# A change to a kernel

A Trainium2 kernel in raw Bass. Each change is traced through the code before it is run; then its result is given, and at the end why.

## The inputs

From the reference program:

~~~python
D_MODEL = 1024
BATCH = 1
SEQ = 512
DEPTH = 2
CHUNK = 64
N_META = 16
N_MIXERS = 2
D_FF = 4 * D_MODEL
EPS = 1e-6
M_HEADS = 8
M_DQK = D_MODEL // (2 * M_HEADS)
M_DV = D_MODEL // M_HEADS
M_QK = M_HEADS * M_DQK
M_V = M_HEADS * M_DV
M_IN = 2 * M_QK + 2 * M_V + 2 * M_HEADS
M_CHUNK = 64
A_HEADS = 8
A_DH = D_MODEL // (2 * A_HEADS)
A_DV = 2 * A_DH
Q_BLOCK = 128
SUBLN_EPS = 1e-5
N_MLSTM = (DEPTH + 1) // 2
N_DIFF = DEPTH // 2
kernel_name = "hybrid_mlstm_diffattn_stream_encoder"
_drawn_inputs = setup_inputs
def setup_inputs(seed: int = 0) -> dict:
    key = jax.random.key(seed)
    ks = jax.random.split(key, 16)
    nrm = jax.random.normal
    f32 = jnp.float32
    x = nrm(ks[0], (BATCH, SEQ, D_MODEL), f32)
    meta_tokens = nrm(ks[1], (N_META, D_MODEL), f32)
    norm_gains = 1.0 + 0.02 * nrm(ks[2], (DEPTH, 2, D_MODEL), f32)
    mlstm_w_in = nrm(ks[3], (N_MLSTM, D_MODEL, M_IN), f32) * D_MODEL ** -0.5
    ig_bias = 0.1 * nrm(ks[4], (N_MLSTM, M_HEADS), f32)
    fg_bias = jnp.linspace(3.0, 6.0, M_HEADS, dtype=f32)[None, :] + 0.1 * nrm(ks[5], (N_MLSTM, M_HEADS), f32)
    mlstm_b_gate = jnp.concatenate([ig_bias, fg_bias], axis=-1)
    mlstm_head_gain = 1.0 + 0.02 * nrm(ks[6], (N_MLSTM, M_V), f32)
    mlstm_w_out = nrm(ks[7], (N_MLSTM, M_V, D_MODEL), f32) * M_V ** -0.5
    diff_w_in = nrm(ks[8], (N_DIFF, D_MODEL, 3 * D_MODEL), f32) * D_MODEL ** -0.5
    diff_lambda = 0.1 * nrm(ks[9], (N_DIFF, 4, A_DH), f32)
    diff_head_gain = 1.0 + 0.02 * nrm(ks[10], (N_DIFF, A_HEADS * A_DV), f32)
    diff_w_out = nrm(ks[11], (N_DIFF, A_HEADS * A_DV, D_MODEL), f32) * (A_HEADS * A_DV) ** -0.5
    mlp_w_up = nrm(ks[12], (DEPTH, D_MODEL, D_FF), f32) * D_MODEL ** -0.5
    mlp_w_down = nrm(ks[13], (DEPTH, D_FF, D_MODEL), f32) * D_FF ** -0.5
    final_gain = 1.0 + 0.02 * nrm(ks[14], (D_MODEL,), f32)
    return {"x": x, "meta_tokens": meta_tokens, "norm_gains": norm_gains,
            "mlstm_w_in": mlstm_w_in, "mlstm_b_gate": mlstm_b_gate,
            "mlstm_head_gain": mlstm_head_gain, "mlstm_w_out": mlstm_w_out,
            "diff_w_in": diff_w_in, "diff_lambda": diff_lambda,
            "diff_head_gain": diff_head_gain, "diff_w_out": diff_w_out,
            "mlp_w_up": mlp_w_up, "mlp_w_down": mlp_w_down, "final_gain": final_gain}
def setup_inputs(seed=0):
    import zlib
    import numpy as np
    out = dict(_drawn_inputs(seed))
    spreads = {}
    factors = {'mlstm_head_gain': 5.08, 'diff_lambda': 8.0, 'diff_head_gain': 7.245, 'final_gain': 2.853}
    for name, (base, spread) in spreads.items():
        noise = np.random.default_rng([zlib.crc32(name.encode()), seed]).standard_normal(out[name].shape)
        drawn = base * np.exp(spread * noise) if base else spread * noise
        out[name] = __import__('jax').numpy.asarray(drawn.astype(out[name].dtype))
    for name, factor in factors.items():
        out[name] = (out[name] * factor).astype(out[name].dtype)
    return out
~~~

## The kernel

This version passes the check below. Parts that the changes do not touch are left out, as marked.

~~~python
from contextlib import ExitStack
import math
import concourse.bass as bass
from concourse import mybir
ALU = mybir.AluOpType
ACT = mybir.ActivationFunctionType
AX = mybir.AxisListType
F32 = mybir.dt.float32
F32R = mybir.dt.float32r
BF16 = mybir.dt.bfloat16
ds = bass.ds
P = 128
# ... lines 13 to 15 left out
T = NMETA + X
HALF = T // 2
CB = D // P
FF = 4096
GROUPS = FF // D
HEADS = 8
# ... lines 22 to 56 left out
SLOT = {"A11": 0, "A12": 1, "S2": 2, "S3": 3, "S1": 4, "S4": 5, "A22": 6}
# ... lines 58 to 63 left out
ALL = [(0, HALF), (HALF, HALF)]
# ... lines 65 to 67 left out
QSPLIT = 256
PIECES = [(0, 0, 256, B_S0, 0), (1, 128, 256, B_S0, 256),
# ... lines 70 to 72 left out
DCOL = [sum(q[2] - q[1] for q in PIECES[:n]) for n in range(len(PIECES) + 1)]
DW = DCOL[-1]
D_FULL = DCOL[-2]
# ... lines 76 to 96 left out
def exists(h):
    return not isinstance(h, int) or 0 <= h < HEADS
def program(nc, a, out):
    with ExitStack() as ctx:
# ... lines 101 to 125 left out
        tbuf = new("tbuf", [P, T])
        abuf_at = cursor[0]
        abuf = new("abuf", [P, T])
        acc = new("acc", [P, T])
        rb = new("rb", [P, T])
        ident = new("ident", [P, P])
        ones_r = new("ones_r", [P, P], F32R)
        ones = ones_r[:, :].bitcast(F32)
# ... lines 134 to 137 left out
        bias_i = new("bias_i", [HEADS, 1])
        bias_f = new("bias_f", [64, 1])
# ... lines 140 to 150 left out
        qkf, vf0, nf = (place(n, [P, T], F32, w0, limit) for n in ("qkf", "vf0", "nf"))
        sqh, sql = (place(n, [P, T], F32R, w0, limit) for n in ("sqh", "sql"))
        dmat = place("dmat", [P, DW], F32, w0, limit)
# ... lines 154 to 158 left out
        ks, qhs, qls, vh, vl, of, mbc, nmbc = (
# ... lines 160 to 170 left out
        for half, at in ((0, r0), (1, w0)):
# ... lines 172 to 178 left out
        t1 = place("t1", [P, HALF], F32, w0, limit)
# ... lines 180 to 182 left out
        gx, gabs, gexp, gln, glf, gone = (place(n, [64, T], F32, w0, a_end)
                                          for n in ("gx", "gabs", "gexp", "gln", "glf", "gone"))
        gi, gb, gu, gm, gnm = (place(n, [HEADS, T], F32, w0, a_end) for n in ("gi", "gb", "gu", "gm", "gnm"))
# ... lines 186 to 221 left out
        ps = ctx.enter_context(nc.psum_tensor("ps", [P, 8, 512], F32))
        gate_rows = nc.dram_tensor("gate_rows", [2 * HEADS, T], F32).ap()
        def sem(name):
            return ctx.enter_context(nc.semaphore(name))
        def sems(names):
            return [sem(n) for n in names.split()]
        raw_in = [sem(f"raw_in{i}") for i in range(RAW)]
        mrow_in = [sem(f"mrow_in{i}") for i in range(2)]
        nrow_in = [sem(f"nrow_in{i}") for i in range(2)]
        small_in, gains_in, more_in, meta_come, lamv_in, m_sent, nm_sent, out_sent = sems("small_in gains_in more_in meta_come lamv_in m_sent nm_sent out_sent")
        ones_made, consts, ident_made, gain_t, gain_rd, gw_zero, gwh_done, gw_ready = sems(
            "ones_made consts ident_made gain_t gain_rd gw_zero gwh_done gw_ready")
        x_t, hx_rd, meta_t0, hm_rd, ym_made, ym_hi, ym_lo = sems("x_t hx_rd meta_t0 hm_rd ym_made ym_hi ym_lo")
        split_hi, split_lo, unit_done, evac = sems("split_hi split_lo unit_done evac")
        h_ready, yh_done, y_ready, sq_done, acc_done, sum_done, ln_done, rb_ready = sems(
            "h_ready yh_done y_ready sq_done acc_done sum_done ln_done rb_ready")
        sqa_done, ah_done, a_ready = sems("sqa_done ah_done a_ready")
# ... lines 239 to 245 stand in the diff
            "stack_hi stack_lo v_t dexp dready emn_done")
        s_done, p_ready, pv_done, den_done, num_rd, den_sq, x_rd, ssq_done, t_rd = sems(
            "s_done p_ready pv_done den_done num_rd den_sq x_rd ssq_done t_rd")
        dsum_first, dsum_done, dsh_done, dsl_done = sems("dsum_first dsum_done dsh_done dsl_done")
        lsig, w_done, hln_done, e_done, rs_rd, z_mul, zh_rd, z_ready = sems(
            "lsig w_done hln_done e_done rs_rd z_mul zh_rd z_ready")
# ... lines 252 to 254 left out
        qhi_done, qlo_done, khi_done, klo_done, v_t1, vt_rd1, meta_t, meta_rd = sems(
            "qhi_done qlo_done khi_done klo_done v_t1 vt_rd1 meta_t meta_rd")
        pv_done1, pv_sq1, pv_rd1, ssq_done1, hln_done1, rs_rd1, z_mul1, zh_rd1 = sems(
# ... lines 258 to 261 left out
        rden_rd, e1_rd, attn_rd, at_t, at_rd, atl_rd = sems("rden_rd e1_rd attn_rd at_t at_rd atl_rd")
        mask_base, mask_half, mask_made, qm_done, vtl_rd1, metal_rd, vm_rd1, vm_dup, meta_dup = sems(
            "mask_base mask_half mask_made qm_done vtl_rd1 metal_rd vm_rd1 vm_dup meta_dup")
        lam_dve, lam_act = sems("lam_dve lam_act")
        hg_done, fsum, fln, frs, fmul_act, fmul_dve = sems("hg_done fsum fln frs fmul_act fmul_dve")
# ... lines 267 to 271 left out
        def halves(t):
            return t.rearrange("p (s n) -> p s n", s=2)
# ... lines 274 to 305 left out
        def _(sp):
# ... lines 307 to 312 left out
            sp.dma_start(bias_i[:, :], bg[0:HEADS, :]).then_inc(small_in, 16)
            sp.dma_start(bias_f[FG_ROW:FG_ROW + HEADS, :], bg[HEADS:2 * HEADS, :]).then_inc(small_in, 16)
            load_x(1)
            def load(slot, src, split=None):
                if split is not None:
                    sp.wait_ge(split_lo, split)
                sp.dma_start(raw[:, slot, :, :], src).then_inc(raw_in[slot], 16)
            def load_unit(slot, src, split):
                sp.wait_ge(split_lo, split)
# ... lines 322 to 325 left out
            def head0(h, split):
                for j in range(3):
                    if split is not None:
                        sp.wait_ge(split_lo, split + j)
# ... lines 330 to 376 left out
        def _(pool):
            nc.gpsimd.memset(ones, 1.0).then_inc(ones_made, 1)
            pool.wait_ge(ones_made, 1)
            nc.gpsimd.affine_select(out=ident[:, :], in_=ones, compare_op=ALU.is_equal, fill=0.0, base=0,
                                    pattern=[[-1, P]], channel_multiplier=1).then_inc(ident_made, 1)
            nc.gpsimd.memset(gwh[:, :, :].bitcast(F32), 0.0).then_inc(gw_zero, 1)
            nc.gpsimd.memset(gwl[:, :, :].bitcast(F32), 0.0).then_inc(gw_zero, 1)
            nc.gpsimd.memset(eps_d[:, :], EPS).then_inc(consts, 1)
            nc.gpsimd.memset(eps_s[:, :], SUBLN_EPS).then_inc(consts, 1)
            nc.gpsimd.memset(head_mean[:, :].bitcast(F32), 1.0 / P).then_inc(consts, 1)
            pool.wait_ge(consts, 3)
# ... lines 388 to 405 stand in the diff
                pool.dma_start(nmbc[p][:, :], gate_rows[ds(n + HEADS, 1), :].broadcast_to([P, T])).then_inc(nrow_in[p], 16)
            def step0(hd, par, pair):
# ... lines 408 to 414 stand in the diff
                        blk = dmat[0:w, c0:c0 + w]
                        last = nc.gpsimd.affine_select(out=blk, in_=blk, compare_op=ALU.is_ge, fill=0.0, base=0,
                                                       pattern=[[1, w]], channel_multiplier=-1)
# ... lines 418 to 423 stand in the diff
            for hd in range(-2, HEADS):
                step0(hd, hd % 2, hd // 2)
            pool.wait_ge(z_ready, HEADS)
            pool.dma_start(lamv[:, :, :], a["diff_lambda"][0:1].broadcast_to([P, 4, DQK])).then_inc(lamv_in, 16)
            pool.wait_ge(m_done, DONE[PAIRS - 5, "A22"])
# ... lines 429 to 452 left out
            with pool.Fori(0, HEADS - 1) as i:
                pool.wait_ge(sq_hi1, i + 1)
                nc.gpsimd.tensor_tensor(sql1[:, :], abuf[:, NMETA:T], sqh1[:, :].bitcast(F32),
                                        ALU.subtract).then_inc(sq_lo1, 1)
        @block.scalar
        def _(act):
            def copy(o, i, scale=1.0):
                return nc.scalar.activation(o, i, ACT.Copy, scale=scale)
            def split(u, k, layer):
                if k % 2 == 0:
                    o = u - (U_OUT0, U_OUT1)[layer]
                    act.wait_ge(raw_in[k // 2], 32 * layer + 16 + 16 * (o == 6) if k == 2 else 16 * layer + 16)
                wait(act, unit_done, u - RING + 1)
                copy(wh[:, k, :, :], raw[:, k // 2, :, P * (k % 2):P * (k % 2) + P]).then_inc(split_hi, 1)
            def split_unit(u, j, layer, head):
                act.wait_ge(unit_in[j], head * 16 + (CAME[layer][j] + 1) * 16)
                if layer == 0 and j == 0:
                    act.wait_ge(half_in, head * 16 + 16)
                wait(act, unit_done, u - 2)
                copy(wh[:, j, :, :], raw[:, j // 2, :, P * (j % 2):P * (j % 2) + P]).then_inc(split_hi, 1)
            def norm_prep(n, b, spans):
                t0 = spans[0][0]
                copy(yh[:, b, t0:T], h[:, b, t0:T], gains[:, 8 * n + b:8 * n + b + 1]).then_inc(yh_done, 1)
                act.wait_ge(acc_done, 8 * n + b)
                nc.scalar.activation(abuf[:, t0:T], h[:, b, t0:T], ACT.Square).then_inc(sq_done, 1)
            def norm_factor(n, spans, bank=B_SUM):
                act.wait_ge(sum_done, n + 1)
                src = ps[:, bank:bank + 2, 0:HALF] if len(spans) == 2 else ps[:, bank, 0:X]
                nc.scalar.activation(tokens(rb[:, :], spans), src, ACT.Ln, bias=eps_d[:, 0:1], scale=1.0 / D).then_inc(ln_done, 1)
                act.wait_ge(ln_done, n + 1)
                nc.scalar.activation(tokens(rb[:, :], spans), tokens(rb[:, :], spans), ACT.Exp, scale=-0.5).then_inc(rb_ready, 1)
# ... lines 484 to 493 left out
            for c in range(CB):
# ... lines 495 to 498 left out
                    copy(yh[:, :, 0:NMETA], ym[:, :, :]).then_inc(ym_hi, 1)
                wait(act, acc_done, c - 1)
                nc.scalar.activation((tbuf if c % 2 else abuf)[:, :], h[:, c, :], ACT.Square).then_inc(sq_done, 1)
                if c in (0, 2):
                    split_unit(c // 2, c // 2, 0, 0)
# ... lines 504 to 521 stand in the diff
                act.wait_ge(nrow_in[1 - par], pair * 16 + 16 * (par + 1))
                nc.scalar.activation(nmbc[1 - par][:, :], nmbc[1 - par][:, :], ACT.Exp, scale=2.0).then_inc(emn_done, 1)
            def step0(hd, par, pair):
                n1, nxt = hd + 1, exists(hd + 1)
                first = isinstance(hd, int) and hd < 0
                if exists(hd):
                    wait(act, pv_done, hd)
                    for n, (c0, c1) in enumerate(P_CUTS):
                        act.wait_ge(p_done, hd * len(P_CUTS) + (n + 1))
                        rows = 16 if c0 == D_FULL else P
                        copy(phi[0:rows, c0:c1], dmat[0:rows, c0:c1]).then_inc(ph_done, 1)
                if nxt and not first:
                    split_unit(n1 * 3 + 2, 2, 0, n1)
# ... lines 535 to 537 left out
                if exists(hd):
                    act.wait_ge(evac, hd * 3 + 3)
                    wait(act, w_done, hd)
                    nc.scalar.activation(tbuf[:, :], of[par][:, :], ACT.Abs).then_inc(lsig, 1)
                    act.wait_ge(lsig, hd * 3 + 1)
                    nc.scalar.activation(tbuf[:, :], tbuf[:, :], ACT.Exp, scale=-1.0).then_inc(lsig, 1)
                    act.wait_ge(lsig, hd * 3 + 2)
                    nc.scalar.activation(tbuf[:, :], tbuf[:, :], ACT.Ln, bias=1.0).then_inc(lsig, 1)
                if nxt:
                    act.wait_ge(evac, n1 * 3 + 1)
                    wait(act, s_done, hd)
                    copy(ks[1 - par][0:64, :], qkf[64:128, :])
# ... lines 550 to 555 stand in the diff
                        copy(gains[:, 32:56], ps[:, B_SUM, 64:88]).then_inc(ucol_rd, 1)
                if exists(hd):
                    act.wait_ge(pv_done, hd + 1)
                    wait(act, z_ready, hd)
                    wait(act, ssq_done, hd)
                    for b, t0, t1 in ((B_ND, 0, QSPLIT), (B_ND + 1, QSPLIT, T)):
                        copy(nf[:, t0:t1], ps[:, b, 0:t1 - t0], gains[:, ds(hd + 32, 1)])
                        last = nc.scalar.activation(abuf[:, t0:t1], ps[:, b, 0:t1 - t0], ACT.Square)
# ... lines 564 to 566 left out
                if nxt and not first:
                    decays(n1, par, pair)
                if exists(hd):
                    act.wait_ge(den_done, hd + 1)
                    nc.scalar.activation(acc[:, 0:QSPLIT], ps[:, B_ND, 0:QSPLIT], ACT.Square)
                    nc.scalar.activation(acc[:, QSPLIT:T], ps[:, B_ND + 1, 0:T - QSPLIT], ACT.Square).then_inc(den_sq, 1)
# ... lines 573 to 583 stand in the diff
                    if not nxt:
                        split(U_OUT0 + 3, 3, 0)
                    act.wait_ge(e_done, hd + 1)
                    nc.scalar.activation(acc[:, :], acc[:, :], ACT.Exp).then_inc(rs_rd, 1)
                if nxt:
                    act.wait_ge(v_t, n1 + 1)
                    wait(act, pv_done, hd)
# ... lines 591 to 599 stand in the diff
                    copy(ah[:, ds(hd, 1), :].rearrange("p o t -> p (o t)"), nf[:, :]).then_inc(zh_rd, 1)
            heads_loop(act, 1, step0, tail=0)
            def plain_hi(layer, i, m):
                act.wait_ge(m_raw[i % 2], 16 * (PAIRS // 2 * layer + i // 2 + 1))
                if i >= 2:
                    act.wait_ge(m_done, layer * N_DONE + last_plain_use(i, m))
# ... lines 606 to 608 left out
            def out_product(layer, base, n, spans):
                for k in range(8):
                    if k < 4:
                        split(base + k + 4, k, layer)
                    elif k < 6:
# ... lines 614 to 618 left out
            def mlp(layer, spans):
# ... lines 620 to 622 left out
                def form_hi(i, group):
                    act.wait_ge(s_made, 4 * (ranks + RANK[i] - 1) + (3 if group == "S23" else 4))
                    act.wait_ge(m_done, items + last_use(i, "S3" if group == "S23" else "S4"))
                    rows = slice(8, 16) if group == "S23" else slice(16, 24)
                    copy(hi[1 - i % 2][:, rows, :], lof[1 - i % 2][:, rows, :]).then_inc(m_hi, 1)
# ... lines 628 to 634 left out
                def snap(i):
                    act.wait_ge(m_done, items + DONE[i, "A11"])
                    wait(act, c_done, 7 * (ranks + RANK[i] - 1) - 7 + SUMS["U2"])
                    copy(t1[:, 0:w], ps[:, bank_of(i, "A11"), 0:w]).then_inc(t1_done, 1)
# ... lines 639 to 652 left out
                def last_down(i, m):
# ... lines 654 to 657 left out
                    else:
                        wait(act, acc_done, 32 + k)
                        nc.scalar.activation(abuf[:, NMETA:T], h[:, k, NMETA:T], ACT.Square).then_inc(sq_done, 1)
# ... lines 661 to 717 left out
            nc.scalar.activation(lam[:, 2:4], lam[:, 0:2], ACT.Exp).then_inc(lam_act, 1)
# ... lines 719 to 747 left out
            def step1(hd, par, pair):
# ... lines 749 to 776 left out
                if exists(hd - 1):
# ... lines 778 to 781 left out
                    wait(act, z_ready, hd + (HEADS - 1))
# ... lines 783 to 785 left out
                if exists(n1):
                    act.wait_ge(evac, n1 * 3 + (U_IN1 + 1))
# ... lines 788 to 804 left out
                if exists(n1):
                    act.wait_ge(evac, n1 * 3 + (U_IN1 + 2))
# ... lines 807 to 813 left out
                if exists(hd - 1):
                    act.wait_ge(ssq_done1, hd)
                    nc.scalar.activation(acc[:, NMETA:T], ps[:, B_PV1, :], ACT.Ln, bias=eps_s[:, 0:1]).then_inc(hln_done1, 1)
                    act.wait_ge(hln_done1, hd)
                    nc.scalar.activation(acc[:, NMETA:T], acc[:, NMETA:T], ACT.Exp, scale=-0.5).then_inc(rs_rd1, 1)
# ... lines 819 to 826 left out
            nc.scalar.activation(lam[:, 0:4], ps[:, 0, 0:4], ACT.Ln, bias=eps_d[:, 0:1], scale=1.0 / D).then_inc(fln, 1)
            act.wait_ge(fln, 1)
            nc.scalar.activation(lam[:, 0:4], lam[:, 0:4], ACT.Exp, scale=-0.5).then_inc(frs, 1)
# ... lines 830 to 834 left out
        def _(dve):
            V = nc.vector
            def split(u, k):
                dve.wait_ge(split_hi, u + 1)
                V.tensor_tensor(wl[:, k, :, :], raw[:, k // 2, :, P * (k % 2):P * (k % 2) + P],
                                wh[:, k, :, :].bitcast(F32), ALU.subtract).then_inc(split_lo, 1)
            def norm_prep(n, b, spans):
                t0 = spans[0][0]
                dve.wait_ge(yh_done, 8 * n + b + 1)
                V.scalar_tensor_tensor(yl[:, b, t0:T], h[:, b, t0:T], gains[:, 8 * n + b:8 * n + b + 1],
                                       yh[:, b, t0:T].bitcast(F32), ALU.mult, ALU.subtract).then_inc(y_ready, 1)
                dve.wait_ge(sq_done, 8 * n + b + 1)
                if b == 0:
                    V.tensor_copy(acc[:, t0:T], abuf[:, t0:T]).then_inc(acc_done, 1)
                else:
                    dve.wait_ge(acc_done, 8 * n + b)
                    V.tensor_tensor(acc[:, t0:T], acc[:, t0:T], abuf[:, t0:T], ALU.add).then_inc(acc_done, 1)
            def scaled(u, k, spans, dest, src=None):
                dve.wait_ge(unit_done, u + 1)
                V.tensor_tensor(tokens(dest, spans), src or banks(k, spans), tokens(rb[:, :], spans), ALU.mult).then_inc(evac, 1)
# ... lines 855 to 862 left out
            V.tensor_tensor(ym[:, :, :], h[:, :, 0:NMETA],
                            gains[:, 0:CB].rearrange("p (c o) -> p c o", o=1).broadcast_to([P, CB, NMETA]),
                            ALU.mult).then_inc(ym_made, 1)
# ... lines 866 to 869 left out
            V.tensor_copy(gwh[:, :, FG_ROW:FG_ROW + HEADS], graw[:, :, HEADS:2 * HEADS]).then_inc(gwh_done, 1)
            dve.wait_ge(gwh_done, 1)
            V.tensor_tensor(gwl[:, :, 0:HEADS], graw[:, :, 0:HEADS], gwh[:, :, 0:HEADS].bitcast(F32), ALU.subtract)
            V.tensor_tensor(gwl[:, :, FG_ROW:FG_ROW + HEADS], graw[:, :, HEADS:2 * HEADS],
                            gwh[:, :, FG_ROW:FG_ROW + HEADS].bitcast(F32), ALU.subtract).then_inc(gw_ready, 1)
            dve.wait_ge(ym_hi, 1)
            V.tensor_tensor(yl[:, :, 0:NMETA], ym[:, :, :], yh[:, :, 0:NMETA].bitcast(F32), ALU.subtract).then_inc(ym_lo, 1)
            def low(c):
                dve.wait_ge(yh_done, c + 1)
                V.scalar_tensor_tensor(yl[:, c, NMETA:T], ps[:, 4 + c % 2, :], gains[:, c:c + 1], yh[:, c, NMETA:T].bitcast(F32),
                                       ALU.mult, ALU.subtract).then_inc(y_ready, 1)
            for c in range(0, CB, 2):
                low(c)
                low(c + 1)
                if c in (0, 4):
                    split(c // 4, c // 4)
# ... lines 886 to 913 stand in the diff
            def column_sums(hd):
                d = dsum
                at = lambda n: dmat[:, DCOL[n]:DCOL[n + 1]]
                wait(dve, den_done, hd)
                V.tensor_tensor(d[:, 128:256], dmat[:, 128:256], at(1), ALU.add)
                V.tensor_copy(d[:, 0:128], dmat[:, 0:128])
                V.tensor_tensor(d[:, 256:528], at(2), at(4), ALU.add).then_inc(dsum_first, 1)
                dve.wait_ge(dsum_first, hd * 3 + 1)
                V.tensor_tensor(d[:, 256:528], d[:, 256:528], at(5), ALU.add).then_inc(dsum_first, 1)
                dve.wait_ge(dsum_first, hd * 3 + 2)
                V.tensor_tensor(d[:, 384:528], d[:, 384:528], at(3), ALU.add).then_inc(dsum_first, 1)
                dve.wait_ge(dsum_first, hd * 3 + 3)
                V.tensor_tensor(d[0:16, 512:528], d[0:16, 512:528], dmat[0:16, D_FULL:DW], ALU.add).then_inc(dsum_done, 1)
            def step0(hd, par, pair):
                n1, nxt = hd + 1, exists(hd + 1)
                first = isinstance(hd, int) and hd < 0
                if exists(hd):
# ... lines 931 to 938 left out
                    V.scalar_tensor_tensor(dm[0:16, D_FULL:DW], ps[0:16, B_S0 + 3, 272:288], SCORE_SCALE,
                                           dm[0:16, D_FULL:DW], ALU.mult, ALU.mult).then_inc(p_done, 1)
                    wait(dve, pv_done, hd)
                    for n, (c0, c1) in enumerate(P_CUTS):
                        rows = 16 if c0 == D_FULL else P
                        dve.wait_ge(ph_done, hd * len(P_CUTS) + (n + 1))
                        last = V.tensor_tensor(plo[0:rows, c0:c1], dm[0:rows, c0:c1],
                                               phi[0:rows, c0:c1].bitcast(F32), ALU.subtract)
                    last.then_inc(p_ready, 1)
                    column_sums(hd)
                    if nxt:
                        scaled(n1 * 3, 0, ALL, qkf[:, :])
                        split(n1 * 3 + 2, 2)
                    dve.wait_ge(dsh_done, hd + 1)
# ... lines 953 to 968 stand in the diff
                if nxt and not first:
                    wait(dve, v_t, n1)
                    scaled(n1 * 3 + 1, 1, ALL, vf0[:, :])
                if exists(hd):
# ... lines 973 to 981 stand in the diff
                    dve.wait_ge(x_rd, hd + 1)
                    V.scalar_tensor_tensor(acc[:, 0:QSPLIT], acc[:, 0:QSPLIT], EPS, ps[:, B_ND, 0:QSPLIT],
                                           ALU.mult, ALU.add)
                    V.scalar_tensor_tensor(acc[:, QSPLIT:T], acc[:, QSPLIT:T], EPS, ps[:, B_ND + 1, 0:T - QSPLIT],
                                           ALU.mult, ALU.add).then_inc(t_rd, 1)
                if nxt and not first:
                    split(n1 * 3 + 4, 1)
                if exists(hd):
                    dve.wait_ge(hln_done, hd + 1)
                    dve.wait_ge(w_done, hd + 1)
                    V.scalar_tensor_tensor(acc[:, :], acc[:, :], -0.5, of[par][:, :], ALU.mult, ALU.add).then_inc(e_done, 1)
                    if not nxt:
                        split(U_OUT0 + 3, 3)
# ... lines 995 to 1001 stand in the diff
                    V.tensor_tensor(nf[:, :], nf[:, :], acc[:, :], ALU.mult).then_inc(z_mul, 1)
                if nxt:
                    dve.wait_ge(vh_done, n1 + 1)
                    V.tensor_tensor(vl[1 - par][:, 0:4, :], ps[:, B_ND, :].rearrange("p (s e) -> p s e", e=P),
                                    vh[1 - par][:, 0:4, :].bitcast(F32), ALU.subtract)
                    V.tensor_tensor(vl[1 - par][0:16, 4, :], ps[0:16, B_ND + 1, 0:P],
                                    vh[1 - par][0:16, 4, :].bitcast(F32), ALU.subtract).then_inc(vl_done, 1)
                if exists(hd):
                    dve.wait_ge(zh_rd, hd + 1)
                    V.tensor_tensor(blk(al, hd), nf[:, :], blk(ah, hd).bitcast(F32), ALU.subtract).then_inc(z_ready, 1)
            heads_loop(dve, 1, step0, tail=0)
            def residual(u, k, b, spans, ready=None, src=None):
                dve.wait_ge(unit_done, u + 1)
                ins = V.tensor_tensor(tokens(h[:, b, :], spans), src or banks(k, spans), tokens(h[:, b, :], spans), ALU.add)
                ins.then_inc(evac, 1)
                if ready is not None:
                    dve.wait_ge(evac, u + 1)
                    V.nop().then_inc(h_ready, 1)
            def plain_lo(layer, i, m):
                dve.wait_ge(m_hi, layer * N_READY + READY[i, m])
                V.tensor_tensor(lo[1 - i % 2][:, slots(i, m), :], raw[:, i % 2, :, P * m:P * m + P],
                                hi[1 - i % 2][:, slots(i, m), :].bitcast(F32), ALU.subtract).then_inc(m_lo, 1)
# ... lines 1024 to 1031 left out
            def mlp(layer, spans):
# ... lines 1033 to 1050 left out
                def form_lo(i, group):
                    dve.wait_ge(s_made, 4 * (ranks + RANK[i]))
                    dve.wait_ge(m_hi, layer * N_READY + READY[i, group])
                    rows = slice(8, 16) if group == "S23" else slice(16, 24)
                    V.tensor_tensor(lo[1 - i % 2][:, rows, :], lof[1 - i % 2][:, rows, :],
                                    hi[1 - i % 2][:, rows, :].bitcast(F32), ALU.subtract).then_inc(m_lo, 1)
                def natural_lo(i, both):
                    dve.wait_ge(m_hi, layer * N_READY + READY[i, "A1" if both else "A22"])
                    rows, src = (slice(0, 8), raw[:, i % 2, :, 0:P]) if both else (slice(24, 28), raw[:, i % 2, 4:8, P:2 * P])
                    V.tensor_tensor(lo[1 - i % 2][:, rows, :], src, hi[1 - i % 2][:, rows, :].bitcast(F32),
                                    ALU.subtract).then_inc(m_lo, 1)
                def block_of(i, m):
                    return 8 * (4 * layer + i // 8) + 2 * (i % 8) + m
                def total(i, name):
                    base = 7 * (ranks + RANK[i] - 1)
                    p = lambda product: ps[:, bank_of(i, product), 0:w]
                    first, second = slice(t0, mid), slice(mid, T)
# ... lines 1068 to 1095 left out
                    V.tensor_tensor(o, x, y, ALU.add).then_inc(c_done, 1)
                def act_lo(i, m):
                    b, k = block_of(i, m), 2 * (i % 8) + m
                    dve.wait_ge(ah_done, b + 1)
                    V.tensor_tensor(al[:, k, t0:T], ab[m][:, t0:T], ah[:, k, t0:T].bitcast(F32), ALU.subtract).then_inc(a_ready, 1)
                def evacuate(i, m):
                    dve.wait_ge(m_done, items + DONE[i, m])
                    src = plain_out(layer, i, m)
                    if is_up(i):
# ... lines 1105 to 1107 left out
                        V.scalar_tensor_tensor(tokens(tb[m][:, :], spans), src, 0.0, tokens(rb[:, :], spans),
                                               ALU.max, ALU.mult).then_inc(m_evac, 1)
                        return
                    k = 2 * (i % 8) + m - 8
                    V.tensor_tensor(tokens(h[:, k, :], spans), src, tokens(h[:, k, :], spans), ALU.add).then_inc(m_evac, 1)
                    if i >= PAIRS - 4:
# ... lines 1114 to 1117 left out
                        else:
                            dve.wait_ge(sq_done, 32 + k + 1)
                            if k == 0:
                                V.tensor_copy(acc[:, NMETA:T], abuf[:, NMETA:T]).then_inc(acc_done, 1)
                            else:
                                dve.wait_ge(acc_done, 32 + k)
                                V.tensor_tensor(acc[:, NMETA:T], acc[:, NMETA:T], abuf[:, NMETA:T], ALU.add).then_inc(acc_done, 1)
                def scaled_y(b0):
                    dve.wait_ge(unit_done, (U_OUT0, U_OUT1)[layer] + 8)
                    dve.wait_ge(evac, (U_OUT0, U_OUT1)[layer] + 8)
                    dve.wait_ge(rb_ready, norm + 1)
                    for b in range(b0, b0 + 4):
                        V.scalar_tensor_tensor(yn[b // 2][:, b % 2, t0:T], h[:, b, t0:T], gain(b), rb[:, t0:T],
                                               ALU.mult, ALU.mult).then_inc(yn_done, 1)
# ... lines 1132 to 1278 left out
            def step1(hd, par, pair):
# ... lines 1280 to 1326 left out
                if isinstance(hd, int) and hd == HEADS:
                    dve.wait_ge(sq_hi1, HEADS)
                    V.tensor_tensor(sql1[:, :], abuf[:, NMETA:T], sqh1[:, :].bitcast(F32), ALU.subtract).then_inc(sq_lo1, 1)
                if exists(hd - 1):
                    dve.wait_ge(rs_rd1, hd)
                    V.tensor_tensor(zf[:, :], zf[:, :], acc[:, NMETA:T], ALU.mult).then_inc(z_mul1, 1)
# ... lines 1333 to 1347 left out
            for i in range(4):
                dve.wait_ge(out_t[1], i + 1)
                V.tensor_scalar(fin[:, i, X:D], ps[:, OUT_BANKS[i][1], :], lam[:, i:i + 1], None, ALU.mult).then_inc(fmul_dve, 1)
        @block.tensor
        def _(pe):
            mm = nc.tensor.matmul
            def blocks(u, slot, mh, ml, spans, bank, free, kb0=0, kb1=CB, block_wait=None):
                if kb0 == 0:
                    pe.wait_ge(split_lo, u + 1)
                    wait(pe, evac, free)
                for kb in range(kb0, kb1):
                    if block_wait is not None:
                        block_wait(kb)
# ... lines 1361 to 1371 left out
            def mean_squares(n, spans, bank=B_SUM):
                pe.wait_ge(acc_done, 8 * n + 8)
# ... lines 1374 to 1376 left out
            def y_block(n):
                return lambda kb: pe.wait_ge(y_ready, 8 * n + kb + 1)
            def z_block(layer):
                return lambda kb: pe.wait_ge(z_ready, HEADS * layer + kb + 1)
            def part0(n1, j, kb0, kb1):
                first = isinstance(n1, int) and n1 == 0
                if first and j == 2:
                    pe.wait_ge(ln_done, 1)
                bank = 2 * j if first else B_S0 if j == 1 else 0
                blocks(n1 * 3 + j, j, yh, yl, ALL, bank, 0 if first else n1 * 3 + min(j, 1), kb0, kb1)
            def out_part0(k, kb0, kb1):
                if kb0 == 0 and k > 0:
                    pe.wait_ge(p_ready, HEADS)
                blocks(U_OUT0 + k, k, ah, al, ALL, 2 * k, U_OUT0, kb0, kb1, z_block(0))
            def weighted(par, passes, done):
                seen = set()
                for n, (j, t0, t1, _, _) in enumerate(PIECES):
                    rows = TILES0[j][1]
                    b, c = (B_ND, t0) if t1 <= QSPLIT else (B_ND + 1, t0 - QSPLIT)
                    for i, (what, lo) in enumerate(passes):
# ... lines 1397 to 1399 left out
                        seen.add(b)
                last.then_inc(done, 1)
            def step0(hd, par, pair):
                n1, nxt = hd + 1, exists(hd + 1)
                first = isinstance(hd, int) and hd < 0
                if exists(hd):
                    pe.wait_ge(stack_lo, hd + 1)
                    wait(pe, p_ready, hd)
                    if isinstance(hd, int) and hd == 0:
                        pe.wait_ge(evac, 3)
                        pe.wait_ge(consts, 6)
                    for j, t0, t1, b, c in PIECES:
                        s0, rows = TILES0[j]
                        for m, q in enumerate((qhs[par], qls[par])):
                            last = mm(ps[0:rows, b, c:c + t1 - t0], ks[par][:, s0:s0 + rows], q[:, t0:t1],
                                      start=(m == 0), stop=(m == 1))
                    last.then_inc(s_done, 1)
                if nxt and not first:
                    part0(n1, 0, 0, CB)
                elif not nxt:
                    out_part0(0, 0, 6)
                if exists(hd):
                    pe.wait_ge(p_ready, hd + 1)
                    pe.wait_ge(vl_done, hd + 1)
                    v_hi, v_lo = lambda rows, j: vh[par][0:rows, j, :], lambda rows, j: vl[par][0:rows, j, :]
                    weighted(par, ((v_hi, False), (v_hi, True), (v_lo, False)), pv_done)
                if nxt and not first:
                    part0(n1, 1, 0, CB)
                elif not nxt:
                    out_part0(1, 0, 4)
                if exists(hd):
                    pe.wait_ge(num_rd, hd + 1)
                    pe.wait_ge(dsl_done, hd + 1)
                    for b, t0, t1 in ((B_ND, 0, QSPLIT), (B_ND + 1, QSPLIT, T)):
                        for m, d in enumerate((dsh, dsl)):
                            last = mm(ps[:, b, 0:t1 - t0], ones_r[:, :], d[:, t0:t1], start=(m == 0), stop=(m == 1))
                    last.then_inc(den_done, 1)
                if nxt:
                    part0(n1, 2, 0, 4)
                else:
                    out_part0(1, 4, 7)
                if exists(hd):
                    pe.wait_ge(den_sq, hd + 1)
                    pe.wait_ge(sq_lo, hd + 1)
                    for b, t0, t1 in ((B_ND, 0, QSPLIT), (B_ND + 1, QSPLIT, T)):
# ... lines 1445 to 1460 stand in the diff
                    wait(pe, t_rd, n1)
                    for s, (t0, w) in enumerate(TILES0):
                        o = ps[:, B_ND, P * s:P * (s + 1)] if w == P else ps[0:w, B_ND + 1, 0:P]
                        last = nc.tensor.transpose(o, vf0[:, t0:t0 + w], ident[:, :])
                    last.then_inc(v_t, 1)
            def turn_x(c):
# ... lines 1467 to 1484 left out
            for kb in range(CB):
                pe.wait_ge(y_ready, kb + 1)
                if kb + 2 < CB:
                    turn_x(kb + 2)
                if kb == 0:
                    pe.wait_ge(ym_lo, 1)
                for n, (w, m) in enumerate(((gwh, yh), (gwh, yl), (gwl, yh))):
                    for s, (t0, w_) in enumerate(ALL):
                        last = mm(ps[0:40, 6 + s, 0:w_], w[:, kb, :], m[:, kb, t0:t0 + w_],
                                  start=(kb == 0 and n == 0), stop=(kb == CB - 1 and n == 2))
# ... lines 1495 to 1506 stand in the diff
            for k in range(3):
                out_part0(k, 7, CB)
            pe.wait_ge(t_rd, HEADS)
            for k in range(3, 8):
                blocks(U_OUT0 + k, k % 4, ah, al, ALL, 2 * (k % 4), U_OUT0 + k - 3)
# ... lines 1512 to 1518 left out
            def mlp(layer, spans):
# ... lines 1520 to 1524 left out
                def plain(i, m, first, end):
                    if first == 0:
                        plain_waits(i, m)
                    b, half = plain_bank(layer, i, m), 1 - i % 2
                    mh, ml = (yh, yl) if is_up(i) else (ah, al)
                    for kb in range(first, end):
                        if (i, m) == (0, 0):
                            pe.wait_ge(y_ready, 8 * norm + kb + 1)
                        if not is_up(i) and i % 8 == 4 and m == 0:
                            pe.wait_ge(a_ready, 8 * (4 * layer + i // 8) + kb + 1)
# ... lines 1535 to 1540 left out
                def plain_waits(i, m):
                    pe.wait_ge(m_lo, ready + READY[i, m])
                    c = PLAINS[i, m] - 1
                    if i < 2:
                        pe.wait_ge(evac, u_out + 5 + 2 * i + m)
# ... lines 1546 to 1553 left out
                def product(i, name):
# ... lines 1555 to 1574 left out
                    row = 4 * SLOT[name]
# ... lines 1576 to 1602 left out
            def part(n1, j, kb0, kb1, block_wait=None):
                free = n1 * 3 + (U_IN1 + (-2, 0, 2)[j])
                first = isinstance(n1, int) and n1 == 0
# ... lines 1606 to 1610 left out
                blocks(n1 * 3 + (U_IN1 + j), j, yh, yl, SEQ if j == 0 else ALL, bank, free, kb0, kb1, block_wait)
# ... lines 1612 to 1658 left out
            def step1(hd, par, pair):
                n1, nxt = hd + 1, exists(hd + 1)
# ... lines 1661 to 1790 left out
~~~

## The check

Each version is built for the chip and then run in the instruction-level simulator with its race detector on. The run must end, and the outputs must be finite and agree with the reference within bounds. A version can fail by a data race, a semaphore race, a deadlock, NaN or inf, wrong values, a read of memory that it has not written, or a refusal by the build. The simulator fills memory that was never written with NaN and refuses most reads of bytes that still belong to an earlier tile. The race detector takes semaphore waits and drains, with what follows from them, as order. Queue order serves between TensorE's matmuls and transposes, except in the row-tile case below; on another engine it does not order a compute instruction's write after an earlier compute instruction's read, whatever the distance. It also counts as data races, when nothing orders them, two engines on one PSUM bank and 32-partition quadrant, reads included; two matmuls from different row tiles of one tiling mode into one bank and quadrant; and two Pool instructions in which different Q7 cores both read or both write the same 16 partitions, the cores being counted from each operand's start partition. A wait on an engine's compute instruction covers its earlier compute instructions. Most reads of SBUF or PSUM bytes last written under another tensor's name are refused, padding included.

## Change 1, to the kernel above

~~~diff
--- before.py
+++ after.py
@@ -239,7 +239,7 @@
         m_raw = [sem(f"m_raw{i}") for i in range(RAW)]
         m_hi, m_lo, s_made, m_done, c_done, m_relu, m_evac = sems("m_hi m_lo s_made m_done c_done m_relu m_evac")
         yn_done, t_made, th_done, tl_done, y2_hi, y2_lo, t1_done = sems("yn_done t_made th_done tl_done y2_hi y2_lo t1_done")
-        gate_mm, gate_dve, gate_act, u_t, ucol_rd = sems("gate_mm gate_dve gate_act u_t ucol_rd")
+        gate_mm, gate_dve, gate_act, u_t, ucol_rd, m_spread = sems("gate_mm gate_dve gate_act u_t ucol_rd m_spread")
         sq_hi, sq_lo, sq_hi1, sq_lo1 = sems("sq_hi sq_lo sq_hi1 sq_lo1")
         p_done, ph_done, vh_done, vl_done = sems("p_done ph_done vh_done vl_done")
         stack_hi, stack_lo, v_t, dexp, dready, emn_done = sems(
@@ -388,18 +388,15 @@
             for par in range(2):
                 nc.gpsimd.memset(qls[par][64:128, :].bitcast(F32), 0.0).then_inc(consts, 1)
             pool.wait_ge(consts, 5)
-            for c in range(1, CB):
+            for c in range(1, CB - 1):
                 pool.wait_ge(sq_done, c + 1)
                 wait(pool, acc_done, c if c > 1 else 0)
                 nc.gpsimd.tensor_tensor(acc[:, :], abuf[:, :] if c == 1 else acc[:, :], (abuf, tbuf)[c % 2][:, :],
                                         ALU.add).then_inc(acc_done, 2 if c == 1 else 1)
             nc.gpsimd.memset(gone[:, :], 1.0).then_inc(consts, 1)
             pool.wait_ge(consts, 6)
-            pool.wait_ge(gate_dve, 8)
+            pool.wait_ge(gate_dve, 7)
             pool.dma_start(gate_rows[0:HEADS, :], gm[:, :]).then_inc(m_sent, 16)
-            pool.wait_ge(gate_dve, 10)
-            pool.dma_start(gate_rows[HEADS:2 * HEADS, :], gnm[:, :]).then_inc(nm_sent, 16)
-            pool.wait_ge(m_sent, 16)
             def m_row(n, p):
                 pool.dma_start(mbc[p][:, :], gate_rows[ds(n, 1), :].broadcast_to([P, T])).then_inc(mrow_in[p], 16)
             def nm_row(n, p):
@@ -408,7 +405,8 @@
                 n1, n2 = hd + 1, hd + 2
                 if exists(n2):
                     wait(pool, dexp, n1)
-                    m_row(n2, par)
+                    if not (isinstance(hd, int) and n2 == 0):
+                        m_row(n2, par)
                 if exists(n1):
                     pool.wait_ge(dexp, n1 + 1)
                     for c0, w in DIAG:
@@ -418,6 +416,9 @@
                     last.then_inc(dready, 1)
                 if exists(n2):
                     if isinstance(hd, int) and n2 == 0:
+                        pool.wait_ge(gate_dve, 9)
+                        pool.dma_start(gate_rows[HEADS:2 * HEADS, :], gnm[:, :]).then_inc(nm_sent, 16)
+                        pool.wait_ge(m_sent, 16)
                         pool.wait_ge(nm_sent, 16)
                     wait(pool, x_rd, n1)
                     nm_row(n2, par)
@@ -504,18 +505,24 @@
             split_unit(2, 2, 0, 0)
             norm_factor(0, ALL, 4)
             fg = slice(FG_ROW, FG_ROW + HEADS)
-            act.wait_ge(gate_dve, 2)
-            nc.scalar.activation(gabs[fg, :], gx[fg, :], ACT.Abs).then_inc(gate_act, 1)
+            act.wait_ge(gate_dve, 1)
+            nc.scalar.activation(gabs[fg, :], gx[fg, :], ACT.Abs, bias=bias_f[fg, 0:1]).then_inc(gate_act, 1)
             act.wait_ge(gate_act, 1)
             nc.scalar.activation(gexp[fg, :], gabs[fg, :], ACT.Exp, scale=-1.0).then_inc(gate_act, 1)
             act.wait_ge(gate_act, 2)
             nc.scalar.activation(gln[fg, :], gexp[fg, :], ACT.Ln, bias=1.0).then_inc(gate_act, 1)
             def decays(n1, par, pair):
                 wait(act, dsum_done, n1)
-                act.wait_ge(mrow_in[1 - par], pair * 16 + 16 * (par + 1))
+                first = isinstance(n1, int) and n1 == 0
+                if first:
+                    act.wait_ge(m_spread, 1)
+                else:
+                    act.wait_ge(mrow_in[1 - par], pair * 16 + 16)
                 for n, (j, t0, t1, _, _) in enumerate(PIECES):
                     rows = TILES0[j][1]
-                    last = nc.scalar.activation(dmat[0:rows, DCOL[n]:DCOL[n + 1]], mbc[1 - par][0:rows, t0:t1], ACT.Exp,
+                    half = t0 // QSPLIT
+                    m = ps[0:rows, half, t0 - QSPLIT * half:t1 - QSPLIT * half] if first else mbc[1 - par][0:rows, t0:t1]
+                    last = nc.scalar.activation(dmat[0:rows, DCOL[n]:DCOL[n + 1]], m, ACT.Exp,
                                                 bias=ucol[0:rows, j, ds(n1, 1)], scale=-1.0)
                 last.then_inc(dexp, 1)
             def row(par, pair):
@@ -550,6 +557,8 @@
                     copy(qhs[1 - par][0:64, :], qkf[0:64, :])
                     copy(qhs[1 - par][64:128, :], qkf[0:64, :]).then_inc(stack_hi, 1)
                     if first:
+                        split_unit(3, 0, 0, 1)
+                        split_unit(4, 1, 0, 1)
                         act.wait_ge(u_t, 1)
                         copy(ucol[:, 0:4, :], ps[:, B_SUM, 0:32].rearrange("p (s g) -> p s g", s=4))
                         copy(ucol[0:16, 4, :], ps[0:16, B_SUM, 32:40])
@@ -573,11 +582,13 @@
                     if not nxt:
                         act.wait_ge(unit_done, U_OUT0)
                         split(U_OUT0 + 2, 2, 0)
-                if nxt:
+                if nxt and not first:
                     split_unit(n1 * 3 + 3, 0, 0, n1 + 1)
-                    if not first:
-                        split_unit(n1 * 3 + 4, 1, 0, n1 + 1)
-                        row(par, pair)
+                    split_unit(n1 * 3 + 4, 1, 0, n1 + 1)
+                    row(par, pair)
+                if first:
+                    act.wait_ge(ucol_rd, 1)
+                    decays(0, 1, -1)
                 if exists(hd):
                     act.wait_ge(t_rd, hd + 1)
                     nc.scalar.activation(acc[:, :], acc[:, :], ACT.Ln).then_inc(hln_done, 1)
@@ -591,9 +602,6 @@
                     copy(vh[1 - par][:, 0:4, :], ps[:, B_ND, :].rearrange("p (s e) -> p s e", e=P))
                     copy(vh[1 - par][0:16, 4, :], ps[0:16, B_ND + 1, 0:P]).then_inc(vh_done, 1)
                 if first:
-                    split_unit(4, 1, 0, 1)
-                    act.wait_ge(ucol_rd, 1)
-                    decays(0, 1, -1)
                     row(1, -1)
                 if exists(hd):
                     act.wait_ge(z_mul, hd + 1)
@@ -886,28 +894,39 @@
                 if c + 2 < CB:
                     x_out(c + 2)
                     x_out(c + 3)
+            dve.wait_ge(sq_done, CB)
+            dve.wait_ge(acc_done, CB - 1)
+            V.tensor_tensor(acc[:, :], acc[:, :], tbuf[:, :], ALU.add).then_inc(acc_done, 1)
             ig, fg = slice(0, HEADS), slice(FG_ROW, FG_ROW + HEADS)
             split(2, 2)
             dve.wait_ge(rb_ready, 1)
             dve.wait_ge(gate_mm, 1)
             V.tensor_tensor(halves(gx[fg, :]), ps[fg, 6:8, 0:HALF], halves(rb[fg, :]), ALU.mult).then_inc(gate_dve, 1)
-            dve.wait_ge(gate_dve, 1)
+            V.tensor_tensor(halves(gi[:, :]), ps[ig, 6:8, 0:HALF], halves(rb[ig, :]), ALU.mult).then_inc(gate_dve, 1)
+            dve.wait_ge(gate_act, 1)
             V.tensor_scalar(gx[fg, :], gx[fg, :], bias_f[fg, 0:1], None, ALU.add).then_inc(gate_dve, 1)
-            V.tensor_tensor(halves(gi[:, :]), ps[ig, 6:8, 0:HALF], halves(rb[ig, :]), ALU.mult).then_inc(gate_dve, 1)
+            scaled(0, 0, ALL, qkf[:, :])
             dve.wait_ge(gate_dve, 3)
-            V.tensor_scalar(gi[:, :], gi[:, :], bias_i[:, 0:1], None, ALU.add).then_inc(gate_dve, 1)
             dve.wait_ge(gate_act, 3)
             V.scalar_tensor_tensor(glf[ig, :], gx[fg, :], 0.0, gln[fg, :], ALU.min, ALU.subtract).then_inc(gate_dve, 1)
-            dve.wait_ge(gate_dve, 5)
+            dve.wait_ge(gate_dve, 4)
             dve.wait_ge(consts, 6)
             V.tensor_tensor_scan(gb[:, :], gone[ig, :], glf[ig, :], 0.0, ALU.mult, ALU.add).then_inc(gate_dve, 1)
+            dve.wait_ge(gate_dve, 5)
+            V.scalar_tensor_tensor(gu[:, :], gi[:, :], bias_i[:, 0:1], gb[:, :], ALU.add, ALU.subtract).then_inc(gate_dve, 1)
             dve.wait_ge(gate_dve, 6)
-            V.tensor_tensor(gu[:, :], gi[:, :], gb[:, :], ALU.subtract).then_inc(gate_dve, 1)
+            V.tensor_tensor_scan(gm[:, :], gu[:, :], gu[:, :], 0.0, ALU.max, ALU.max).then_inc(gate_dve, 1)
+            def stacks_lo(n1, par):
+                dve.wait_ge(stack_hi, n1 + 1)
+                q, k = qkf[0:64, :], qkf[64:128, :]
+                V.tensor_tensor(ks[1 - par][64:128, :], k, ks[1 - par][0:64, :].bitcast(F32), ALU.subtract)
+                V.tensor_tensor(qls[1 - par][0:64, :], q, qhs[1 - par][0:64, :].bitcast(F32),
+                                ALU.subtract).then_inc(stack_lo, 1)
+            stacks_lo(0, 1)
+            scaled(1, 1, ALL, vf0[:, :])
             dve.wait_ge(gate_dve, 7)
-            V.tensor_tensor_scan(gm[:, :], gu[:, :], gu[:, :], 0.0, ALU.max, ALU.max).then_inc(gate_dve, 1)
+            V.tensor_tensor(gnm[:, :], gb[:, :], gm[:, :], ALU.add).then_inc(gate_dve, 1)
             dve.wait_ge(gate_dve, 8)
-            V.tensor_tensor(gnm[:, :], gb[:, :], gm[:, :], ALU.add).then_inc(gate_dve, 1)
-            dve.wait_ge(gate_dve, 9)
             V.tensor_scalar(gnm[:, :], gnm[:, :], -1.0, NM_MAX, ALU.mult, ALU.min).then_inc(gate_dve, 1)
             def blk(t, j):
                 return t[:, ds(j, 1), :].rearrange("p o t -> p (o t)")
@@ -953,16 +972,11 @@
                     V.tensor_tensor(dsl[:, :], dsum[:, :], dsh[:, :].bitcast(F32), ALU.subtract).then_inc(dsl_done, 1)
                     dve.wait_ge(lsig, hd * 3 + 3)
                     V.scalar_tensor_tensor(of[par][:, :], of[par][:, :], 0.0, tbuf[:, :], ALU.min, ALU.subtract).then_inc(w_done, 1)
-                if nxt:
-                    if first:
-                        scaled(0, 0, ALL, qkf[:, :])
-                        scaled(1, 1, ALL, vf0[:, :])
-                        scaled(2, 0, ALL, of[0][:, :], ps[:, 4:6, 0:HALF])
-                    dve.wait_ge(stack_hi, n1 + 1)
-                    q, k = qkf[0:64, :], qkf[64:128, :]
-                    V.tensor_tensor(ks[1 - par][64:128, :], k, ks[1 - par][0:64, :].bitcast(F32), ALU.subtract)
-                    V.tensor_tensor(qls[1 - par][0:64, :], q, qhs[1 - par][0:64, :].bitcast(F32),
-                                    ALU.subtract).then_inc(stack_lo, 1)
+                if first:
+                    split(3, 0)
+                    scaled(2, 0, ALL, of[0][:, :], ps[:, 4:6, 0:HALF])
+                elif nxt:
+                    stacks_lo(n1, par)
                 if exists(hd):
                     dve.wait_ge(sq_hi, hd + 1)
                     V.tensor_tensor(sql[:, :], abuf[:, :], sqh[:, :].bitcast(F32), ALU.subtract).then_inc(sq_lo, 1)
@@ -973,9 +987,9 @@
                     dve.wait_ge(den_sq, hd + 1)
                     dve.wait_ge(emn_done, hd + 1)
                     V.tensor_tensor(acc[:, :], acc[:, :], nmbc[par][:, :], ALU.max).then_inc(x_rd, 1)
-                if nxt:
+                if nxt and not first:
                     split(n1 * 3 + 3, 0)
-                elif exists(hd):
+                elif exists(hd) and not nxt:
                     split(U_OUT0 + 2, 2)
                 if exists(hd):
                     dve.wait_ge(ssq_done, hd + 1)
@@ -995,7 +1009,6 @@
                 if nxt and not first:
                     scaled(n1 * 3 + 2, 0, ALL, of[1 - par][:, :])
                 if first:
-                    dve.wait_ge(ucol_rd, 1)
                     split(4, 1)
                 if exists(hd):
                     dve.wait_ge(rs_rd, hd + 1)
@@ -1445,16 +1458,22 @@
                         for m, sq in enumerate((sqh, sql)):
                             last = mm(ps[:, b, 0:t1 - t0], head_mean[:, :], sq[:, t0:t1], start=(m == 0), stop=(m == 1))
                     last.then_inc(ssq_done, 1)
-                if nxt:
+                if nxt and not first:
                     part0(n1, 2, 4, CB)
                 if first:
-                    pe.wait_ge(gate_dve, 7)
+                    pe.wait_ge(gate_dve, 6)
                     pe.wait_ge(rb_ready, 1)
                     for s, (t0, w) in enumerate(TILES0):
                         last = nc.tensor.transpose(ps[0:w, B_SUM, 8 * s:8 * s + 8], gu[:, t0:t0 + w],
                                                    ident[0:HEADS, 0:HEADS])
                     pe.wait_ge(more_in, 3 * 16)
                     nc.tensor.transpose(ps[:, B_SUM, 64:88], more_rows[:, :], ident[0:24, 0:24]).then_inc(u_t, 1)
+                    pe.wait_ge(gate_dve, 7)
+                    pe.wait_ge(evac, 1)
+                    for s, (t0, t1) in enumerate(((0, QSPLIT), (QSPLIT, T))):
+                        last = mm(ps[:, s, 0:t1 - t0], ones[0:1, :], gm[0:1, t0:t1], start=True, stop=True)
+                    last.then_inc(m_spread, 1)
+                    part0(n1, 2, 4, CB)
                     pe.wait_ge(ucol_rd, 1)
                 if nxt:
                     pe.wait_ge(evac, n1 * 3 + 2)
@@ -1495,12 +1514,12 @@
                 if kb == CB - 1:
                     last.then_inc(gate_mm, 1)
                     mean_squares(0, ALL, 4)
-                if kb >= 1:
+                if 1 <= kb < 6:
                     part0(0, 0, kb - 1, kb)
-                if kb >= 4:
+                if 4 <= kb < 6:
                     part0(0, 1, kb - 4, kb - 3)
-            part0(0, 0, 7, CB)
-            part0(0, 1, 4, CB)
+            part0(0, 0, 5, CB)
+            part0(0, 1, 2, CB)
             heads_loop(pe, 1, step0, tail=0)
             out_part0(0, 6, 7)
             out_part0(2, 0, 7)
~~~

### Trace

1. Hunks in order.
- Semaphores: `m_spread` is added.
- Pool sums: the loop ends at c=6. The gm DMA waits on `gate_dve` 7. The gnm DMA and the `m_sent` wait move into step0(-2).
- Pool step0: `m_row(0, 0)` is dropped.
- ACT gates: Abs takes `bias_f`. `decays` for head 0 reads `ps` banks 0 and 1 after `m_spread`, and the `mrow_in` count changes.
- ACT step0(-1): the splits of units 3 and 4 move ahead of `u_t`. `decays(0, 1, -1)` moves ahead of the vh copies.
- DVE: takes the last acc add. The gate chain is renumbered, and `scaled(0)`, `stacks_lo(0, 1)` and `scaled(1)` are woven in.
- DVE step0: `split(3, 0)` comes before `scaled(2)`, and the `ucol_rd` wait before `split(4, 1)` is gone.
- PE step0(-1): `gate_dve` waits become 6 and 7. Two K=1 matmuls write banks 0 and 1, and the second half of unit 2 follows them.
- PE prologue: the unit 0 and unit 1 parts are redistributed.

2. Sum of squares. Pool c=1 adds 2, and c=2..6 add 1 each, so `acc_done` reaches 7. The c=7 square goes to `tbuf` (odd), and ACT waits for 6 before writing it, which covers Pool's c=5 read of `tbuf`. DVE waits `sq_done` 8 and `acc_done` 7, adds `tbuf`, and gives 8. `mean_squares` waits for 8. This closes.

3. Gate counts. gx=1, gi=2, gx+bias=3, glf=4, gb=5, gu=6, gm=7, gnm=8, clamped gnm=9. Pool waits 7 before sending gm and 9 before sending gnm. PE waits 6 for gu and 7 for gm. Each count matches.
DVE overwrites gx only after `dve.wait_ge(gate_act, 1)`, so ACT's Abs has read it. `gu` is (gi + bias_i) - gb, the old value.

4. Who orders `bias_f` for ACT? The passing code read it on DVE with no new load wait between the first gx instruction and that read. Whatever ordered the load therefore precedes the increment to `gate_dve` 1, and ACT waits for that. Operand and bias both start at FG_ROW. This closes.

5. `mrow_in`. Pool now sends row 1 to index 1 (hd=-1), row 2 to index 0 (hd=0) and row 3 to index 1 (hd=1). ACT at hd=0 has par 0, pair 0: index 1, wait 16, first DMA. At hd=1: index 0, wait 16, now the first DMA there. At hd=3: pair 1, index 0, wait 32, row 4 is second. At the last, hd=6: par 0, pair 3, index 1, wait 64, row 7 is fourth. All fit. `m_sent` is waited in step0(-2), before `m_row(1, 1)`.

6. Does writing qkf inside the gate chain damage gx or gln? Their placement relies on the omitted `place` and the region bounds, so the addresses cannot be formed. No finding rests on this.

7. PE prologue. Unit 0 gets kb 0..4 in the loop (kb=1..5), then 5..7. Unit 1 gets 0 and 1, then 2..7. Both are complete and in order. `scaled(0)` waits `unit_done` 1 and `scaled(1)` waits 2. Neither unit needs a later DVE result, so there is no cycle.

8. Early splits. `split_unit(3, 0, 0, 1)` waits `unit_done` 1 and `split_unit(4, 1, 0, 1)` waits 2, and both units finish before PE's step0(-1). DVE has already done splits 0 to 2. DVE `split(3, 0)` waits `split_hi` 4, so `split_lo` becomes 4 with no dependence on `u_t` or on the decays. No deadlock appears.

9. The spread matmuls. `ones[0:1, :]` and `gm[0:1, t0:t1]` are both F32 at partition 0. The outputs are 256 and 272 columns, each inside one bank, with start=True. `ones` is 1 throughout, so every partition gets head 0's gm. `pe.wait_ge(evac, 1)` covers DVE's read of banks 0 and 1. ACT waits `m_spread` 1, and each PIECES span falls on one side of QSPLIT. The write-to-read direction is ordered.

10. The other direction: what keeps the next writer of banks 0 and 1 behind ACT's reads? The reads are `ps[0:rows, half, ...]` in `decays(0, 1, -1)`, and their completion is published by `last.then_inc(dexp, 1)`.
The next writer is PE step0(0): `part0(n1, 0, 0, CB)` with n1=1. `first` is false, so `bank` is 0, and ALL puts the halves in banks 0 and 1.

11. PE waits from the spread to that write: `ln_done` 1 (in `part0(n1, 2, 4, CB)`, given by ACT's norm factor before the gates), `ucol_rd` 1, `evac` 2, then in step0(0) `stack_lo` 1, `evac` 3, `consts` 6, then for `blocks` `split_lo` 4 and `evac` 3. `wait(pe, t_rd, 0)` and `wait(pe, p_ready, 0)` carry no count.
- `ucol_rd` is given by ACT's gains copy, which precedes `decays` in ACT's stream. It covers nothing after it.
- `stack_lo` 1 comes from DVE after `stack_hi` 1, earlier still on ACT.
- `split_lo` 4 comes from DVE after `split_hi` 4, given by `split_unit(3, ...)`, now also ahead of `decays`.
- `evac` 3 is `scaled(2)`, which needs only `unit_done` 3 and DVE's own stream. Before it, DVE waited for `stack_hi`, `gate_act` 3 and `split_hi` 4, none at or after `decays`.
- `consts` 6 is Pool's, before the heads.

12. Could a Pool or later ACT signal close it? `dexp` 1 goes to Pool, then `dready` to DVE, and only then to `p_done` and `p_ready`. PE waits `p_ready` 1 after `part0(1, 0)`. ACT's `vh_done` reaches PE through `vl_done` 1, also later. No path from the reads to unit 3's first matmul exists.
The omitted lines of `blocks` follow `for kb` and its block wait. Every unit uses them, and nothing printed suggests a `dexp` wait there.

13. Does the overlap matter on the chip? ACT runs seven activations on banks 0 and 1 while PE needs only the vf0 transposes and the score matmuls before entering bank 0. The Trainium skill's PSUM page says TensorE writing a bank and quadrant that ScalarE is reading raises a collision, and that guarding is per bank and quadrant. The accesses here even share addresses.

14. Remaining places. The u transposes use B_SUM while ACT copies them out. PE returns to B_ND only after `ucol_rd`. Dropping DVE's `ucol_rd` wait leaves gains and ucol ordered through `vh_done`, which follows on ACT. `nrow_in` counts are unchanged, since every `nm_row` remains.

15. Weighing. The counts, the gate arithmetic and the unit order hold. The one fault is that PE's unit 3 overwrites banks 0 and 1 with no order after ACT's decay reads of the spread row. A detector that goes by semaphore order sees that on any schedule, before outputs are compared. The forecast is a data race on those PSUM banks.

Verdict before the run: it fails with a data race (chance of passing: 8 in 100).

### Result

The version failed with a data race.

~~~text
PsumBankConflict: PSUM bank conflict (core 0): Activation READ(ps) and the earlier DVE READ(ps) both use PSUM bank 2, partitions 0-31, and nothing orders them: the earlier instruction is DVE instruction #38 and engine Activation is only synchronized with DVE instructions through #35.
Prior Instruction I-2669 : DVE TensorTensor wait:S[unit_done]>=2 out=[dt.float32@vf0_78_set:[[528, 128], [1, 528]]] in=[dt.float32@ps_set+1024:[[4096, 128], [512, 2], [1, 264]], dt.float32@rb_60_set:[[528, 128], [1, 528]]] op=AluOpType.mult  update:S[evac]++1
Current Instruction I-663 : ACT Activation out=[dt.float32@dmat_82_set+1344:[[1360, 16], [1, 16]]] in=[dt.float32@ps_set+1024:[[4096, 16], [1, 16]], dt.float32@ucol_71_set+32:[[40, 16], [1, 1]], -1, 0] func=ActivationFunctionType.Exp  update:S[dexp]++1
~~~

## Trying a fix

The message names ACT's last decay activation: it reads `ps` from element 1024, 16 rows by 16 columns, and writes `dmat` from 1344, the last piece. That piece starts at token 512, so `half = t0 // QSPLIT` gives 2: bank 2, column 0. There DVE's `scaled(1)` reads unit 1, and `m_spread` orders ACT only through DVE #35, not #38. The spread matmul put tokens 256 to 527 in bank 1, so the values are wrong too; trace step 9 missed this. The half must stop at 1, giving bank 1, columns 256 to 271; a wait would leave the wrong data. The same borrowed banks carry a second fault, found in steps 10 to 12: PE's unit 3 needs `dexp` 1 before writing them, placed after the scores, which do not use banks 0 and 1.

~~~diff
--- before.py
+++ after.py
@@ -521,5 +521,5 @@
                 for n, (j, t0, t1, _, _) in enumerate(PIECES):
                     rows = TILES0[j][1]
-                    half = t0 // QSPLIT
+                    half = min(t0 // QSPLIT, 1)
                     m = ps[0:rows, half, t0 - QSPLIT * half:t1 - QSPLIT * half] if first else mbc[1 - par][0:rows, t0:t1]
                     last = nc.scalar.activation(dmat[0:rows, DCOL[n]:DCOL[n + 1]], m, ACT.Exp,
@@ -1429,4 +1429,6 @@
                     last.then_inc(s_done, 1)
                 if nxt and not first:
+                    if isinstance(hd, int) and hd == 0:
+                        pe.wait_ge(dexp, 1)
                     part0(n1, 0, 0, CB)
                 elif not nxt:
~~~

The last piece now reads bank 1, where the spread row holds tokens 512 to 527, and `dexp` 1 puts all seven decay reads before unit 3. The decays need only `m_spread` and `ucol_rd`, both given before this wait, so no cycle forms; later `dexp` increments follow the counted one on ACT. The left-out region bounds remain the risk, since `qkf`, `vf0` or `dmat` could share bytes with gate tensors. The run reached the last decay without such a report. Chance of passing: 83 in 100.

The patched version passed the check.

The run confirms the two edits together; it tested neither alone, and the patched version was not run on a chip. The patch cures the fault. It keeps the whole change and gives up only the overlap of head 0's decays with unit 3; the scores may still overlap them. "The decays need only `m_spread` and `ucol_rd`" is too narrow: `u_t` 1 and the splits of units 3 and 4 stand before them on ACT, none behind the new wait.

## Why change 1 failed

Two engines may not use one PSUM bank and quadrant unordered, reads included: the message and the Trainium skill's PSUM page give this, the code the index. Before the change the decays read SBUF rows `mbc` after `mrow_in`, so no bank index existed and PE needed only DVE's `evac` for banks 0 and 1. A chip would be harmed: the last piece takes bank 2's contents instead of m on every schedule, and colliding reads mostly return wrong data.

The trace in hindsight. The race was forecast from another cause than the reported one: PE overwriting banks 0 and 1, not the bank 2 read. Steps 10 to 12 decided it; step 9 missed the fault.
- Step 9, "The write-to-read direction is ordered": false for the piece at t0 = 512, whose half is 2, a bank the spread never writes.
- Step 13, "ACT runs seven activations on banks 0 and 1": six do; the seventh reads bank 2. Its "PE needs only the vf0 transposes and the score matmuls" is false too: `part0(n1, 2, 4, CB)`, the second half of unit 2, also stands between the spread and bank 0. It puts no order between ACT's reads and unit 3's writes.
- Step 15, "The one fault": there are two.

The hazard of steps 10 to 12 follows from the printed waits, though the failing run stopped earlier and did not show it. The patched version closes it with `pe.wait_ge(dexp, 1)`; no run had the index mended without that wait. Step 4 inferred an unprinted load wait, step 6 left placement open, and step 12 assumed that the left-out lines of `blocks` hold no such wait.

To carry over. When a read moves from a row buffer to a PSUM tile split unevenly over two banks, evaluate the bank index for every piece, above all the last one, which starts at twice the split, and check that the bank is one the new writer filled.
